# A change to a kernel

A Trainium2 kernel in Tile. Each change is traced through the code before it is run; then its result is given, and at the end why.

## The inputs

From the reference program:

~~~python
D_MODEL = 1024
BATCH = 1
SEQ = 512
DEPTH = 2
HEAD_DIM = 64
SB_HEADS = 8
SB_WIDTH = SB_HEADS * HEAD_DIM
NSA_HEADS = 8
NSA_KV_HEADS = 2
NSA_GROUP = NSA_HEADS // NSA_KV_HEADS
NSA_WIDTH = NSA_HEADS * HEAD_DIM
NSA_KV_WIDTH = NSA_KV_HEADS * HEAD_DIM
NSA_BRANCHES = 3
CMP_LEN = 32
CMP_STRIDE = 16
CMP_HIDDEN = 256
SEL_BLOCK = 64
SEL_TOP_N = 8
WINDOW = 512
Q_BLOCK = 128
ROPE_THETA = 10000.0
NORM_EPS = 1e-6
FORCED_BONUS = 1e4
NEG_INF = -1e30
IN_SPLITS = (SB_WIDTH, SB_WIDTH, SB_WIDTH, SB_WIDTH,
             NSA_WIDTH,
             NSA_KV_WIDTH, NSA_KV_WIDTH,
             NSA_KV_WIDTH, NSA_KV_WIDTH,
             NSA_KV_WIDTH, NSA_KV_WIDTH,
             NSA_BRANCHES * NSA_HEADS,
             NSA_WIDTH,
             D_MODEL, D_MODEL)
N_IN = 4 * SB_WIDTH + NSA_WIDTH + 6 * NSA_KV_WIDTH + NSA_BRANCHES * NSA_HEADS + NSA_WIDTH + 2 * D_MODEL
kernel_name = 'hybrid_stickbreak_nsa_block'
_drawn_inputs = setup_inputs
def setup_inputs(seed: int = 0) -> dict:
    key = jax.random.key(seed)
    ks = jax.random.split(key, 14)
    f32 = jnp.float32
    x = jax.random.normal(ks[0], (BATCH, SEQ, D_MODEL), f32)
    offsets = jax.random.randint(ks[1], (BATCH, 1), 0, SEQ, dtype=jnp.int32)
    positions = (jnp.arange(SEQ, dtype=jnp.int32)[None, :] + offsets).astype(jnp.int32)
    norm_g = 1.0 + 0.02 * jax.random.normal(ks[2], (DEPTH, D_MODEL), f32)
    w_in = jax.random.normal(ks[3], (DEPTH, D_MODEL, N_IN), f32) * D_MODEL ** -0.5
    q_norm_g = 1.0 + 0.02 * jax.random.normal(ks[4], (DEPTH, HEAD_DIM), f32)
    k_norm_g = 1.0 + 0.02 * jax.random.normal(ks[5], (DEPTH, NSA_BRANCHES, HEAD_DIM), f32)
    cmp_pe = 0.1 * jax.random.normal(ks[6], (DEPTH, 2, CMP_LEN, HEAD_DIM), f32)
    cmp_w1 = jax.random.normal(ks[7], (DEPTH, 2, CMP_LEN * HEAD_DIM, CMP_HIDDEN), f32) * (CMP_LEN * HEAD_DIM) ** -0.5
    cmp_b1 = 0.01 * jax.random.normal(ks[8], (DEPTH, 2, CMP_HIDDEN), f32)
    cmp_w2 = jax.random.normal(ks[9], (DEPTH, 2, CMP_HIDDEN, HEAD_DIM), f32) * CMP_HIDDEN ** -0.5
    w_up_a = jax.random.normal(ks[10], (DEPTH, SB_WIDTH, D_MODEL), f32) * SB_WIDTH ** -0.5
    w_up_b = jax.random.normal(ks[11], (DEPTH, NSA_WIDTH, D_MODEL), f32) * NSA_WIDTH ** -0.5
    w_out = jax.random.normal(ks[12], (DEPTH, D_MODEL, D_MODEL), f32) * D_MODEL ** -0.5
    return {'x': x, 'positions': positions, 'norm_g': norm_g, 'w_in': w_in,
            'q_norm_g': q_norm_g, 'k_norm_g': k_norm_g, 'cmp_pe': cmp_pe,
            'cmp_w1': cmp_w1, 'cmp_b1': cmp_b1, 'cmp_w2': cmp_w2,
            'w_up_a': w_up_a, 'w_up_b': w_up_b, 'w_out': w_out}
def setup_inputs(seed=0):
    import zlib
    import numpy as np
    out = dict(_drawn_inputs(seed))
    spreads = {}
    factors = {'norm_g': 5.504, 'q_norm_g': 8.0, 'k_norm_g': 8.0, 'cmp_pe': 4.383, 'cmp_b1': 8.0}
    for name, (base, spread) in spreads.items():
        noise = np.random.default_rng([zlib.crc32(name.encode()), seed]).standard_normal(out[name].shape)
        drawn = base * np.exp(spread * noise) if base else spread * noise
        out[name] = __import__('jax').numpy.asarray(drawn.astype(out[name].dtype))
    for name, factor in factors.items():
        out[name] = (out[name] * factor).astype(out[name].dtype)
    return out
~~~

## The kernel

This version passes the check below. Parts that the changes do not touch are left out, as marked.

~~~python
import math
from contextlib import ExitStack
import numpy as np
import concourse.bass as bass
import concourse.tile as tile
from concourse import mybir
from concourse._compat import with_exitstack
from concourse.masks import make_identity
F32 = mybir.dt.float32
F32R = mybir.dt.float32r
BF16 = mybir.dt.bfloat16
I32 = mybir.dt.int32
AF = mybir.ActivationFunctionType
ALU = mybir.AluOpType
AX = mybir.AxisListType
PSUM = bass.MemoryType.PSUM
P = 128
S = 512
D = 1024
KD = D // P
NT = S // P
DEPTH = 2
NIN = 5912
HD = 64
C_SQ, C_SK, C_SV, C_SZ, C_NQ = 0, 512, 1024, 1536, 2048
C_KC, C_VC, C_KS, C_VS, C_KW, C_VW = 2560, 2688, 2816, 2944, 3072, 3200
C_NG, C_NZ, C_GA, C_GB = 3328, 3352, 3864, 4888
NCMP = 31
EPS = 1e-6
NEG = -1e30
VN = 280
@with_exitstack
def kernel_body(
    ctx: ExitStack,
    tc: tile.TileContext,
    x: bass.AP,
# ... lines 37 to 51 left out
):
    nc = tc.nc
    V, A, T, G = nc.vector, nc.scalar, nc.tensor, nc.gpsimd
    cp = ctx.enter_context(tc.tile_pool(name="cp", bufs=1))
    hp = ctx.enter_context(tc.tile_pool(name="hp", bufs=KD))
    wraw = ctx.enter_context(tc.tile_pool(name="wraw", bufs=3))
    wsp = ctx.enter_context(tc.tile_pool(name="wsp", bufs=3))
    zp = ctx.enter_context(tc.tile_pool(name="zp", bufs=4))
    wk = ctx.enter_context(tc.tile_pool(name="wk", bufs=4))
    ps = ctx.enter_context(tc.tile_pool(name="ps", bufs=1, space=PSUM))
    dram = ctx.enter_context(tc.tile_pool(name="dr", bufs=1, space=bass.MemoryType.DRAM))
    def bank(tag, bufs):
        return ps.tile([P, 512], F32, tag=tag, name=tag, bufs=bufs)
    def acc_bank():
        return bank("acc", 2)
    def s_bank():
        return bank("S", 4)
    def o_bank():
        return bank("o", 2)
    def t_bank():
        return s_bank()
    cst = cp.tile([P, 34], F32, name="cst")
    nc.sync.dma_start(cst, consts_in)
    pos_i = wk.tile([P, 512], I32, tag="wk", name="pos_i")
    nc.sync.dma_start(pos_i, positions[0:1, :].to_broadcast([P, S]))
    identf = cp.tile([P, P], F32, name="identf")
    make_identity(nc, identf)
    identb = cp.tile([P, P], BF16, name="identb")
    V.tensor_copy(identb, identf)
    onesf = cp.tile([P, P], F32, name="onesf")
    V.memset(onesf, 1.0)
    blk = cp.tile([P, P], F32, name="blk")
# ... lines 84 to 86 left out
    nones = cp.tile([P, P], F32R, name="nones")
    V.tensor_scalar(nones, onesf, -1.0, None, op0=ALU.mult)
    scr = wk.tile([P, P], F32, tag="wk", name="scr")
    G.affine_select(scr, onesf, pattern=[[-1, P]], compare_op=ALU.is_ge, fill=0.0, base=0, channel_multiplier=1)
    ntri = cp.tile([P, P], F32R, name="ntri")
    V.tensor_scalar(ntri, scr, -1.0, None, op0=ALU.mult)
    zero = wk.tile([P, P], F32, tag="wk", name="zero")
    V.memset(zero, 0.0)
    mk_sb = cp.tile([P, P], BF16, name="mk_sb")
    mtmp = wk.tile([P, P], F32, tag="wk", name="mtmp")
    G.affine_select(mtmp, zero, pattern=[[1, P]], compare_op=ALU.is_gt, fill=NEG, base=0, channel_multiplier=-1)
    V.tensor_copy(mk_sb, mtmp)
    mk_n = cp.tile([P, 2, P], BF16, name="mk_n")
    mtmp2 = wk.tile([P, P], F32, tag="wk", name="mtmp2")
# ... lines 101 to 103 left out
    mk_c = cp.tile([P, NT, 32], F32, name="mk_c")
# ... lines 105 to 109 left out
    valid = cp.tile([P, NT], F32, name="valid")
    V.memset(valid, 1.0)
    G.affine_select(valid, valid, pattern=[[P, NT]], compare_op=ALU.is_ge, fill=0.0, base=-31, channel_multiplier=1)
    eps_t = cp.tile([P, 1], F32, name="eps_t")
    V.memset(eps_t, EPS)
    halfpi = cp.tile([P, 1], F32, name="halfpi")
    V.memset(halfpi, math.pi / 2)
    smin = wk.tile([32, 2, HD], F32, tag="wk", name="smin")
# ... lines 118 to 123 left out
    pein = wk.tile([P, 2, HD], F32, tag="wk", name="pein")
    for a in range(2):
        nc.sync.dma_start(pein[:, a], cmp_pe.rearrange("l a c d -> (l a c) d"))
    cols = cp.tile([P, 32], F32, name="cols")
    pt = t_bank()
# ... lines 129 to 132 left out
    pe_t = cp.tile([P, DEPTH, 2, 32], F32, name="pe_t")
    pt = t_bank()
# ... lines 135 to 140 left out
    MAGIC = 12582912.0
    def sincos(ang, kt, sin_t, cos_t, sgn):
        V.tensor_scalar(kt, ang, 1.0 / (2 * math.pi), MAGIC, op0=ALU.mult, op1=ALU.add)
        V.tensor_scalar(kt, kt, MAGIC, None, op0=ALU.subtract)
        for c in (C1, C2, C3):
            V.scalar_tensor_tensor(ang, kt, -c, ang, op0=ALU.mult, op1=ALU.add)
        V.tensor_scalar(ang, ang, -3.1415925, 3.1415925, op0=ALU.max, op1=ALU.min)
        A.activation(sin_t, ang, AF.Sin, scale=sgn)
        A.activation(kt, ang, AF.Abs)
        A.activation(cos_t, kt, AF.Sin, bias=halfpi[:kt.shape[0]], scale=-1.0)
    cos_t = cp.tile([P, S], F32, name="cos_t")
    sin_t = cp.tile([P, S], F32, name="sin_t")
    ang = wk.tile([P, S], F32, tag="wk", name="ang")
    kt = wk.tile([P, S], F32, tag="wk", name="kt")
# ... lines 155 to 157 left out
    mpos_i = cp.tile([HD, 32], I32, name="mpos_i")
# ... lines 159 to 162 left out
    mpos = cp.tile([HD, 32], F32, name="mpos")
    V.tensor_copy(mpos, mpos_i)
    mp1 = cp.tile([HD, 1], F32, name="mp1")
    V.tensor_reduce(mp1, mpos, axis=AX.X, op=ALU.add)
    V.tensor_scalar(mp1, mp1, 1.0 / 32, None, op0=ALU.mult)
    mang = cp.tile([HD, 32], F32, name="mang")
    mkt = cp.tile([HD, 32], F32, name="mkt")
    cos_m = cp.tile([HD, 32], F32, name="cos_m")
    sin_m = cp.tile([HD, 32], F32, name="sin_m")
    V.tensor_scalar(mang, cst[:HD, 2:34], mp1, None, op0=ALU.mult)
    sincos(mang, mkt, sin_m, cos_m, 1.0)
    vcz = cp.tile([P, 2, P], F32, name="vcz")
    V.memset(vcz, 0.0)
    xs = [dram.tile([KD, P, S], F32, name=f"xs{l}") for l in range(depth)]
    r_bc = cp.tile([P, S], F32, name="r_bc")
    r_col = cp.tile([P, NT], F32, name="r_col")
    class H:
        pass
    def load_exp_ln():
        ld = tc.keep_in_program_order(A.preload_act_table_set("natural_log_exp_and_others"))
    def sigmoid(dst, src):
        A.activation(dst, src, AF.Sigmoid)
        with tc.high_priority():
            load_exp_ln()
    def finish_r(hs):
        pr = acc_bank()
        T.matmul(pr, onesf, hs.ssq, start=True, stop=True)
        y0 = wk.tile([P, S], F32, tag="wk", name="ry0")
        yy = wk.tile([P, S], F32, tag="wk", name="ryy")
        A.activation(y0, pr, AF.Ln, bias=eps_t, scale=1.0 / D)
        A.activation(y0, y0, AF.Exp, scale=-0.5)
        A.activation(yy, y0, AF.Square)
        vv = wk.tile([P, S], F32, tag="wk", name="rvv")
# ... lines 196 to 199 left out
        pt = t_bank()
# ... lines 201 to 203 left out
    def x_block(hs, l, k, xk):
        nc.sync.dma_start(xs[l][k], xk)
        sq = wk.tile([P, S], F32, tag="wk", name="xsq")
# ... lines 207 to 211 left out
        hh = hp.tile([P, S], F32R, tag="hh", name="hh")
        hl = hp.tile([P, S], F32R, tag="hl", name="hl")
        gc = cols[:, l * KD + k:l * KD + k + 1]
        A.activation(hh, xk, AF.Copy, scale=gc)
        V.scalar_tensor_tensor(hl, xk, gc, hh.bitcast(F32), op0=ALU.mult, op1=ALU.subtract)
        hs.hh.append(hh)
        hs.hl.append(hl)
    def new_h():
        hs = H()
        hs.hh, hs.hl = [], []
        hs.ssq = cp.tile([P, S], F32, tag="ssq", name="ssq")
        return hs
    def raw_tile():
        return wraw.tile([P, 1120], F32, tag="raw", name="raw")
    def split(raw, n):
        hi = wsp.tile([P, 1120], F32R, tag="hi", name="whi")
        lo = wsp.tile([P, 1120], F32R, tag="lo", name="wlo")
        A.activation(hi[:, :n], raw[:, :n], AF.Copy)
        V.tensor_sub(lo[:, :n], raw[:, :n], hi[:, :n].bitcast(F32))
        return hi[:, :n], lo[:, :n]
    def gemm(po, wh, wl, ah, al, start=True, stop=True):
        n = len(ah)
        for k in range(n):
            T.matmul(po, wh[:, k], ah[k], start=start and k == 0, stop=False)
            T.matmul(po, wh[:, k], al[k], start=False, stop=False)
        for k in range(n):
            T.matmul(po, wl[:, k], ah[k], start=False, stop=stop and k == n - 1)
    def w_cols(l, c, pair=False):
        raw = raw_tile()
        rv = raw[:, :1024].rearrange("p (k c) -> p k c", k=KD)
        wv = w_in[l].rearrange("(k p) c -> p k c", p=P)
        if pair:
            for g in range(2):
                nc.sync.dma_start(rv[:, :, g * HD:(g + 1) * HD], wv[:, :, c + 256 * g:c + 256 * g + HD])
        else:
            nc.sync.dma_start(rv, wv[:, :, c:c + P])
        hi, lo = split(raw, 1024)
        return hi.rearrange("p (k c) -> p k c", k=KD), lo.rearrange("p (k c) -> p k c", k=KD)
    def proj(hs, l, c, pair=False):
        wh, wl = w_cols(l, c, pair)
        po = acc_bank()
        gemm(po, wh, wl, hs.hh, hs.hl)
        return po
    def proj_tok(hs, l, pieces, evac):
        n = sum(m for _, m in pieces)
        halves = []
        for half in range(2):
            raw = raw_tile()
            rv = raw[:, :4 * n].rearrange("p (k c) -> p k c", k=4)
            wv = w_in[l][half * 512:(half + 1) * 512].rearrange("(k p) c -> p k c", p=P)
            o = 0
            for c, m in pieces:
                nc.sync.dma_start(rv[:, :, o:o + m], wv[:, :, c:c + m])
                o += m
            hi, lo = split(raw, 4 * n)
            halves.append((hi.rearrange("p (k c) -> p k c", k=4), lo.rearrange("p (k c) -> p k c", k=4)))
        for i in range(NT):
            po = acc_bank()
            sl = slice(i * P, (i + 1) * P)
            for k in range(KD):
                wh, wl = halves[k // 4]
                hh, hl = hs.hh[k][:, sl], hs.hl[k][:, sl]
                T.matmul(po[:, :n], hh, wh[:, k % 4], start=k == 0, stop=False)
                T.matmul(po[:, :n], hh, wl[:, k % 4], start=False, stop=False)
                T.matmul(po[:, :n], hl, wh[:, k % 4], start=False, stop=k == KD - 1)
            evac(i, po)
            yield
    def wkt(name):
        return wk.tile([P, S], F32, tag="wk", name=name)
# ... lines 281 to 288 left out
        A.activation(y0, pm, AF.Ln, bias=eps_t)
        A.activation(y0, y0, AF.Exp, scale=-0.5)
        yy = sq
        A.activation(yy, y0, AF.Square)
        V.scalar_tensor_tensor(yy, pm, EPS, yy, op0=ALU.add, op1=ALU.mult)
        V.scalar_tensor_tensor(yy, yy, -3.0, y0, op0=ALU.add, op1=ALU.mult)
        V.scalar_tensor_tensor(xq, xq, gcol, yy, op0=ALU.mult, op1=ALU.mult)
# ... lines 296 to 303 left out
    def stack_q(X, q):
        for g in range(2):
            a, b = slice(g * HD, (g + 1) * HD), slice((1 - g) * HD, (2 - g) * HD)
            A.activation(X[a, g], q[a], AF.Copy)
            V.tensor_sub(X[b, g], q[a], X[a, g].bitcast(F32))
    load_exp_ln()
    xin = ctx.enter_context(ExitStack())
    xp = xin.enter_context(tc.tile_pool(name="xp", bufs=1))
    x_sb = xp.tile([P, NT, D], F32, name="x_sb")
    for i in range(NT):
        nc.sync.dma_start(x_sb[:, i], x[0, i * P:(i + 1) * P, :])
    hs = new_h()
    for k in range(KD):
        po = acc_bank()
# ... lines 318 to 323 left out
    xin.close()
    def drain(g):
        for _ in g:
            pass
    def weave(mains, fills, nm, nf):
        mains, fills = list(mains), list(fills)
        done = 0
        step = 0
        while mains:
            for g in list(mains):
                if next(g, "end") == "end":
                    mains.remove(g)
                    continue
                step += 1
                while fills and done * nm < step * nf:
                    if next(fills[0], "end") == "end":
                        fills.pop(0)
                    else:
                        done += 1
        for g in fills:
            drain(g)
    for l in range(depth):
        yt = [None] * 4
        with ExitStack() as lc:
            at = lc.enter_context(tc.tile_pool(name=f"at{l}", bufs=1, reuse_waits="tile"))
            sb_in, n_in = {}, {}
            vS = at.tile([P, NT, 512], F32, name="vS")
            kN1 = [at.tile([P, NT, 2, P], F32R, name=f"kN1{g}") for g in range(2)]
            kN2 = at.tile([P, NT, 2, P], F32R, name="kN2")
            vN = at.tile([P, NT, VN], F32, name="vN")
            gkc = at.tile([HD, HD], F32, name="gkc")
            nc.sync.dma_start(gkc, k_norm_g[l, 0:1].to_broadcast([HD, HD]))
            kC1 = at.tile([P, HD], F32R, name="kC1")
            kC2 = at.tile([P, HD], F32R, name="kC2")
            f_t = [at.tile([P, 8, P], F32, tag="P", name=f"f_t{hf}", bufs=3) for hf in range(2)]
            f_v = [f.rearrange("p k (a g c) -> p k a g c", a=2, g=2) for f in f_t]
            for f in f_v:
                V.memset(f[:, :, :, :, NCMP:], 0.0)
            def prep_vs():
                for c in range(2):
                    def evac_s(i, po):
                        A.activation(vS[:, i, c * 256:(c + 1) * 256], po[:, :256], AF.Copy, scale=r_col[:, i:i + 1])
                    yield from proj_tok(hs, l, [(C_SV + c * 256, 256)], evac_s)
            def prep_cmp():
                for a, c in ((0, C_KC), (1, C_VC)):
                    po = proj(hs, l, c)
                    ct = wkt("ct")
                    V.tensor_mul(ct, po, r_bc)
                    for g in range(2):
                        gs = slice(g * HD, (g + 1) * HD)
                        pe_v = pe_t[gs, l, a].rearrange("p (k t) -> p k t", t=2)
                        for t in range(2):
                            src = ct[gs].rearrange("p (c k t) -> p k t c", k=8, t=2)
                            for hf in range(2):
                                V.tensor_tensor(
                                    f_v[hf][t * HD:(t + 1) * HD, :, a, g, 0:NCMP],
                                    src[:, :, t, hf:hf + NCMP],
                                    pe_v[:, hf * 8:(hf + 1) * 8, t:t + 1].to_broadcast([HD, 8, NCMP]),
                                    op=ALU.add)
                    yield
            def prep_k():
                for b, c in ((0, C_KS), (1, C_KW)):
                    po = proj(hs, l, c)
                    kk = wkt("kk")
                    norm_rope(po, cols[:, 18 + 3 * l + 1 + b:18 + 3 * l + 2 + b], kk)
                    kv = kk.rearrange("p (i k) -> p i k", i=NT)
                    for g in range(2):
                        for h in range(2):
                            A.activation(kN1[g][h * HD:(h + 1) * HD, :, b], kv[g * HD:(g + 1) * HD], AF.Copy)
                        gs = slice(g * HD, (g + 1) * HD)
                        V.tensor_sub(kN2[gs, :, b], kv[gs], kN1[g][gs, :, b].bitcast(F32))
                    yield
            def prep_vn():
                def evac_n(i, po):
                    A.activation(vN[:, i], po[:, :VN], AF.Copy, scale=r_col[:, i:i + 1])
                yield from proj_tok(hs, l, [(C_VS, 128), (C_VW, 152)], evac_n)
                sigmoid(vN[:, :, 256:], vN[:, :, 256:])
            def prep_mlp():
                b1t = wk.tile([P, 256], F32, tag="wk", name="b1t")
                w2t = at.tile([P, 2, 2, HD], F32, name="w2t")
# ... lines 404 to 407 left out
                for q in range(4):
                    wm = []
                    for a in range(2):
                        raw = raw_tile()
                        rv = raw[:, :1024].rearrange("p (k c) -> p k c", k=4)
                        nc.sync.dma_start(rv, cmp_w1[l, a, q * 512:(q + 1) * 512].rearrange("(k p) c -> p k c", p=P))
                        wm.append(rv)
                    yield
                    for k in range(4):
                        kc = q * 4 + k
                        for a in range(2):
                            T.matmul(po[a * HD:(a + 1) * HD, :256], f_t[kc // 8][:, kc % 8, a * HD:(a + 1) * HD], wm[a][:, k],
                                     start=kc == 0, stop=kc == 15)
                u1 = at.tile([P, 256], F32, tag="e", name="u1", bufs=2)
                s1 = at.tile([P, 256], F32, tag="e", name="s1", bufs=2)
                V.tensor_add(u1, po[:, :256], b1t)
                sigmoid(s1, u1)
                V.tensor_mul(u1, u1, s1)
                pt = t_bank()
                for t in range(2):
                    T.transpose(pt[:, t * P:(t + 1) * P], u1[:, t * P:(t + 1) * P], identf)
                ht = at.tile([P, 2, P], F32, tag="w", name="ht", bufs=2)
                V.tensor_copy(ht.rearrange("p t c -> p (t c)"), pt[:, :256])
                pt = t_bank()
                for t in range(2):
                    T.matmul(pt[0:HD, 0:HD], ht[:, t, 0:HD], w2t[:, 0, t], start=t == 0, stop=t == 1)
                kc_t = at.tile([HD, HD], F32, name="kc_t")
                V.tensor_copy(kc_t, pt[0:HD, 0:HD])
                hv2 = at.tile([P, 2, 2, HD], F32, tag="w", name="hv2", bufs=2)
                for t in range(2):
                    V.tensor_copy(hv2[:, t], ht[:, t:t + 1, HD:P].to_broadcast([P, 2, HD]))
                pt = t_bank()
                for t in range(2):
                    T.matmul(pt[:, 0:HD], hv2[:, t].rearrange("p a c -> p (a c)"), w2t[:, 1, t], start=t == 0, stop=t == 1)
                for i2 in range(2):
                    for g in range(2):
                        rs = slice(i2 * HD + g * 32, i2 * HD + g * 32 + 32)
                        V.tensor_copy(vcz[rs, i2, g * HD:(g + 1) * HD], pt[rs, 0:HD])
                ksq = at.tile([HD, HD], F32, name="ksq")
                ksv = at.tile([HD, 4], F32, name="ksv")
                A.activation(ksq, kc_t, AF.Square, accum_out=ksv[:, 0:1])
                V.tensor_scalar(ksv[:, 0:1], ksv[:, 0:1], 1.0 / HD, EPS, op0=ALU.mult, op1=ALU.add)
                A.activation(ksv[:, 1:2], ksv[:, 0:1], AF.Ln)
                A.activation(ksv[:, 1:2], ksv[:, 1:2], AF.Exp, scale=-0.5)
                V.tensor_mul(ksv[:, 2:3], ksv[:, 1:2], ksv[:, 1:2])
                V.tensor_mul(ksv[:, 2:3], ksv[:, 2:3], ksv[:, 0:1])
# ... lines 454 to 456 left out
                kr = at.tile([HD, 2, HD], F32, name="kr")
# ... lines 458 to 463 left out
                V.tensor_copy(kr[:, 1], kr[:, 0])
                pt = t_bank()
                T.transpose(pt[:, 0:HD], kr.rearrange("p a d -> p (a d)"), identf[0:HD, 0:HD])
                A.activation(kC1, pt[:, 0:HD], AF.Copy)
                V.tensor_sub(kC2, pt[:, 0:HD], kC1.bitcast(F32))
                V.memset(kC2[HD:P, 0:32].bitcast(F32), 0.0)
                V.memset(kC2[0:HD, 32:HD].bitcast(F32), 0.0)
            def proj_sb(j):
                R = H()
                R.sX = at.tile([P, 2, S], F32R, tag="sX", name="sX", bufs=2)
                R.sK1 = at.tile([P, 2, S], F32R, tag="sK1", name="sK1", bufs=2)
                R.sK2 = at.tile([P, S], F32R, tag="sK2", name="sK2", bufs=2)
                po = proj(hs, l, C_SQ + j * P)
                q = wkt("q")
                V.scalar_tensor_tensor(q, po, 0.125, r_bc, op0=ALU.mult, op1=ALU.mult)
                stack_q(R.sX, q)
                yield
                po = proj(hs, l, C_SK + j * P)
                kk = wkt("kk")
                V.tensor_mul(kk, po, r_bc)
                for g in range(2):
                    gs = slice(g * HD, (g + 1) * HD)
                    for h in range(2):
                        A.activation(R.sK1[h * HD:(h + 1) * HD, g], kk[gs], AF.Copy)
                    V.tensor_sub(R.sK2[gs], kk[gs], R.sK1[gs, g].bitcast(F32))
                sb_in[j] = R
                yield
            def proj_nq(j):
                nX = at.tile([P, 2, S], F32R, tag="nX", name="nX", bufs=2)
                po = proj(hs, l, C_NQ + j * HD, pair=True)
                q = wkt("nq")
                norm_rope(po, cols[:, 16 + l:17 + l], q)
                stack_q(nX, q)
                n_in[j] = nX
                yield
            def proj_z(j):
                y = zp.tile([P, 2, S], F32, tag="y", name="y")
                for b, (c, pr) in enumerate(((C_SZ + j * P, False), (C_NZ + j * HD, True))):
                    po = proj(hs, l, c, pair=pr)
                    V.tensor_mul(y[:, b], po, r_bc)
                    if b == 1:
                        sg = at.tile([P, 2, S], F32, tag="P", name="sg", bufs=3)
                        sigmoid(sg, y)
                        V.tensor_mul(y, y, sg)
                    yield
                yt[j] = y
            def sb_pair(j):
                R = sb_in[j]
                o = o_bank()
                sph, spl = {}, {}
                for kb in range(NT - 1, -1, -1):
                    n = S - kb * P
                    ks = slice(kb * P, (kb + 1) * P)
                    zb = []
                    for h in range(2):
                        gs = slice(h * HD, (h + 1) * HD)
                        z = s_bank()
                        zb.append(z)
                        T.matmul(z[:, :n], R.sK1[:, h, ks], R.sX[:, h, kb * P:], start=True, stop=False)
                        T.matmul(z[:, :n], R.sK2[gs, ks], R.sX[gs, h, kb * P:], start=False, stop=False)
                        T.matmul(z[:, :P], identb, mk_sb, start=False, stop=True)
                    yield
                    for h in range(2):
                        gs = slice(h * HD, (h + 1) * HD)
                        z = zb[h]
                        e = at.tile([P, S], F32, tag="e", name="e", bufs=2)
                        A.activation(e[:, :n], z[:, :n], AF.Abs)
                        A.activation(e[:, :n], e[:, :n], AF.Exp, scale=-1.0)
                        A.activation(e[:, :n], e[:, :n], AF.Ln, bias=1.0)
                        V.scalar_tensor_tensor(e[:, :n], z[:, :n], 0.0, e[:, :n], op0=ALU.max, op1=ALU.add)
                        sph[h, kb] = at.tile([P, n], F32R, tag=f"sph{kb}", name="sph", bufs=2 if kb else 1)
                        spl[h, kb] = at.tile([P, n], F32R, tag=f"spl{kb}", name="spl", bufs=2 if kb else 1)
                        A.activation(sph[h, kb], e[:, :n], AF.Copy)
                        V.tensor_sub(spl[h, kb], e[:, :n], sph[h, kb].bitcast(F32))
                        for kk in range(NT - 1, kb - 1, -1):
                            w = ntri if kk == kb else nones
                            off = (kk - kb) * P
                            for t in (sph, spl):
                                T.matmul(z[:, off:n], w, t[h, kk], start=False, stop=kk == kb and t is spl,
                                         skip_group_check=True)
                        w = at.tile([P, S], F32, tag="w", name="w", bufs=2)
                        A.activation(w[:, :n], z[:, :n], AF.Exp)
                        T.matmul(o[gs, kb * P:], vS[:, kb, (2 * j + h) * HD:(2 * j + h + 1) * HD], w[:, :n],
                                 start=kb == NT - 1, stop=kb == 0, skip_group_check=True)
                        yield
                oa[j] = o
            def nsa_round(j):
                nX = n_in[j]
                pc = s_bank()
                pcv = pc[:, :256].rearrange("p (i g c) -> p i g c", i=NT, g=2)
                for i in range(NT):
                    qs = slice(i * P, (i + 1) * P)
                    for g in range(2):
                        gs = slice(g * HD, (g + 1) * HD)
                        T.matmul(pcv[:, i, g], nX[:, g, qs], kC1[:, g * 32:(g + 1) * 32],
                                 start=True, stop=False, skip_group_check=True)
                        T.matmul(pcv[:, i, g], nX[:, g, qs], kC2[:, g * 32:(g + 1) * 32],
                                 start=False, stop=True, skip_group_check=True)
                sc = at.tile([P, NT, 2, 32], F32, tag="sc", name="sc", bufs=1)
                st = at.tile([P, 3, NT, 2], F32, tag="st", name="st", bufs=2)
                V.tensor_tensor(sc, pcv, mk_c[:, :, None, :].to_broadcast([P, NT, 2, 32]), op=ALU.add)
                V.tensor_reduce(st[:, 0], sc, axis=AX.X, op=ALU.max)
                V.tensor_sub(sc, sc, st[:, 0, :, :, None].to_broadcast([P, NT, 2, 32]))
                A.activation(sc, sc, AF.Exp)
                V.tensor_reduce(st[:, 1], sc, axis=AX.X, op=ALU.add)
                V.reciprocal(st[:, 2], st[:, 1])
                gcmp = vN[:, :, 256:264].rearrange("p i (g r) -> p i g r", g=2)[:, :, :, j]
                V.tensor_mul(st[:, 2], st[:, 2], gcmp)
                V.tensor_mul(st[:, 2], st[:, 2], valid[:, :, None].to_broadcast([P, NT, 2]))
                V.tensor_mul(sc, sc, st[:, 2, :, :, None].to_broadcast([P, NT, 2, 32]))
                pt = s_bank()
                scf = sc.rearrange("p i g c -> p (i g c)")
                for t in range(2):
                    T.transpose(pt[:, t * P:(t + 1) * P], scf[:, t * P:(t + 1) * P], identf)
                pcT = at.tile([P, 2, P], F32, tag="pcT", name="pcT", bufs=1)
                A.activation(pcT.rearrange("p t q -> p (t q)"), pt[:, :256], AF.Copy)
                o = o_bank()
                yield
                for i in range(NT):
                    T.matmul(o[:, i * P:(i + 1) * P], vcz[:, i % 2], pcT[:, i // 2],
                             start=i == 0, stop=False, skip_group_check=True)
                for i in range(NT):
                    qs = slice(i * P, (i + 1) * P)
                    nk = i + 1
                    halves = [(0, min(2, nk))] + ([(2, nk)] if nk > 2 else [])
                    nh = len(halves)
                    pr = [at.tile([P, NT, 2, P], F32, tag="P", name="pr", bufs=3) for _ in range(2)]
                    mx = at.tile([P, 2, 2, 2], F32, tag="mx", name="mx", bufs=3)
                    dn = at.tile([P, 2, 2, 2], F32, tag="dn", name="dn", bufs=3)
                    rc = at.tile([P, 2, 2], F32, tag="rc", name="rc", bufs=3)
                    for g in range(2):
                        gs = slice(g * HD, (g + 1) * HD)
                        sbk = []
                        for a, b in halves:
                            sp = s_bank()
                            w = (b - a) * 256
                            diag = b == nk
                            T.matmul(sp[:, :w], nX[:, g, qs],
                                     kN1[g][:, a:b].rearrange("p k t c -> p (k t c)"), start=True, stop=False)
                            T.matmul(sp[:, :w], nX[gs, g, qs],
                                     kN2[gs, a:b].rearrange("p k t c -> p (k t c)"), start=False, stop=not diag)
                            if diag:
# ... lines 606 to 610 left out
                        if nh == 2:
                            V.tensor_tensor(mx[:, 0, g], mx[:, 0, g], mx[:, 1, g], op=ALU.min)
                        for hf, (a, b) in enumerate(halves):
                            for t in range(2):
                                A.activation(pr[g][:, a:b, t], sbk[hf][:, t], AF.Exp, bias=mx[:, 0, g, t:t + 1],
                                             accum_out=dn[:, hf, g, t:t + 1])
                        if nh == 2:
                            V.tensor_add(dn[:, 0, g], dn[:, 0, g], dn[:, 1, g])
                        V.reciprocal(rc[:, g], dn[:, 0, g])
                        V.tensor_mul(rc[:, g], rc[:, g],
                                     vN[:, i, 264:280].rearrange("p (t g r) -> p t g r", t=2, g=2)[:, :, g, j])
                        for t in range(2):
                            V.tensor_scalar(pr[g][:, :nk, t], pr[g][:, :nk, t], rc[:, g, t:t + 1], None, op0=ALU.mult)
                    yield
                    for kb in range(nk):
                        pt = s_bank()
                        ptv = pt.rearrange("p (g t q) -> p g t q", g=2, t=2)
                        for g in range(2):
                            for t in range(2):
                                T.transpose(ptv[:, g, t], pr[g][:, kb, t], identf)
                        pT = at.tile([P, 2, 2, P], F32, tag="pT", name="pT", bufs=2)
                        if kb % 2 == 0:
                            A.activation(pT.rearrange("p g t q -> p (g t q)"), pt, AF.Copy)
                        else:
                            V.tensor_copy(pT.rearrange("p g t q -> p (g t q)"), pt)
                        for t in range(2):
                            for g in range(2):
                                T.matmul(o[g * HD:(g + 1) * HD, qs], vN[:, kb, t * P + g * HD:t * P + (g + 1) * HD],
                                         pT[:, g, t], start=False, stop=kb == nk - 1 and t == 1,
                                         skip_group_check=True)
                yield
                ob[j] = o
            oa, ob = {}, {}
            def fin(d, b, j):
                V.tensor_mul(yt[j][:, b], yt[j][:, b], d[j])
            drain(prep_vs())
            drain(proj_sb(0))
            weave([sb_pair(0)], [proj_sb(1), prep_k(), prep_cmp(), proj_z(0)], 12, 8)
            fin(oa, 0, 0)
            weave([sb_pair(1)], [prep_vn(), prep_mlp(), proj_nq(0), proj_z(1)], 12, 12)
            fin(oa, 0, 1)
            drain(proj_sb(2))
            weave([sb_pair(2), nsa_round(0)], [proj_sb(3), proj_nq(1), proj_z(2)], 18, 5)
            fin(oa, 0, 2)
            fin(ob, 1, 0)
            weave([sb_pair(3), nsa_round(1)], [proj_nq(2), proj_nq(3), proj_z(3)], 18, 4)
            fin(oa, 0, 3)
            fin(ob, 1, 1)
            weave([nsa_round(2)], [], 6, 0)
            fin(ob, 1, 2)
            weave([nsa_round(3)], [], 6, 0)
            fin(ob, 1, 3)
        with ExitStack() as lc:
            up = lc.enter_context(tc.tile_pool(name=f"up{l}", bufs=1, reuse_waits="tile"))
            last = l == depth - 1
            yh, yl = [], []
            for b in range(2):
                for j in range(4):
                    th = up.tile([P, S], F32R, name=f"yh{b}{j}")
                    tl = up.tile([P, S], F32R, name=f"yl{b}{j}")
                    A.activation(th, yt[j][:, b], AF.Copy)
                    V.tensor_sub(tl, yt[j][:, b], th.bitcast(F32))
                    yh.append(th)
                    yl.append(tl)
            mh, ml = [], []
            for m in range(KD):
                sg = up.tile([P, 2, S], F32, tag="sgu", name="sgu", bufs=2)
# ... lines 678 to 697 left out
                th = up.tile([P, S], F32R, name=f"mh{m}")
                tl = up.tile([P, S], F32R, name=f"ml{m}")
# ... lines 700 to 705 left out
            for n in range(KD):
# ... lines 707 to 711 left out
                xo = up.tile([P, S], F32, tag="xo", name="xo", bufs=2)
                nc.sync.dma_start(xo, xs[l][n])
                gemm(po, hi.rearrange("p (k c) -> p k c", k=KD), lo.rearrange("p (k c) -> p k c", k=KD), mh, ml)
                xk = up.tile([P, S], F32, tag="xk", name="xk", bufs=2)
# ... lines 716 to 718 left out
                else:
# ... lines 720 to 722 left out
                    xo2 = up.tile([P, NT, P], F32, tag="xo2", name="xo2", bufs=2)
# ... lines 724 to 729 left out
_INS = ['x', 'positions', 'norm_g', 'w_in', 'q_norm_g', 'k_norm_g', 'cmp_pe', 'cmp_w1', 'cmp_b1', 'cmp_w2',
        'w_up_a', 'w_up_b', 'w_out']
_OUTS = [((1, S, D), 'float32')]
def shape_constants():
    inv = (10000.0 ** (-np.arange(32) / 32.0)).astype(np.float32)
    c = np.zeros((P, 34), np.float32)
    c[:, 0] = inv[np.arange(P) % 32]
    c[:, 1] = np.where(np.arange(P) % HD < 32, -1.0, 1.0)
    c[:, 2:] = inv
    return c
def kernel(**inputs):
# ... lines 741 to 745 left out
    for name, a in given:
        arrays[f"in_{name}_dram"] = a
        args.append(nc.dram_tensor(f"in_{name}_dram", a.shape, mybir.dt.from_np(a.dtype), kind="ExternalInput").ap())
    for i, (shape, dtype) in enumerate(_OUTS):
        dt = mybir.dt.from_np(np.dtype(dtype))
        args.append(nc.dram_tensor(f"out_{i}_dram", shape, dt, kind="ExternalOutput").ap())
# ... lines 752 to 756 left out
~~~

## The check

Each version is built for the chip and then run in the instruction-level simulator with its race detector on. The run must end, and the outputs must be finite and agree with the reference within bounds. A version can fail by a data race, a semaphore race, a deadlock, NaN or inf, wrong values, a read of memory that it has not written, or a refusal by the build. The simulator fills memory that was never written with NaN and refuses most reads of bytes that still belong to an earlier tile. Tile gives a tile its slot at its first write; tiles of one tag take their slots in the order in which the code first writes them, while other ready work may be reordered; a deadlock over slots is found when the kernel is built. The race detector takes semaphore waits and drains, with what follows from them, as order. Queue order serves between TensorE's matmuls and transposes, except in the row-tile case below; on another engine it does not order a compute instruction's write after an earlier compute instruction's read, whatever the distance. It also counts as data races, when nothing orders them, two engines on one PSUM bank and 32-partition quadrant, reads included; two matmuls from different row tiles of one tiling mode into one bank and quadrant; and two Pool instructions in which different Q7 cores both read or both write the same 16 partitions, the cores being counted from each operand's start partition. A wait on an engine's compute instruction covers its earlier compute instructions. Most reads of SBUF or PSUM bytes last written under another tensor's name are refused, padding included.

## Change 1, to the kernel above

~~~diff
--- before.py
+++ after.py
@@ -29,6 +29,8 @@
 EPS = 1e-6
 NEG = -1e30
 VN = 280
+BOOST_W = 600
+BOOST_A = 400
 @with_exitstack
 def kernel_body(
     ctx: ExitStack,
@@ -67,9 +69,9 @@
     def s_bank():
         return bank("S", 4)
     def o_bank():
-        return bank("o", 2)
+        return bank("o", 1)
     def t_bank():
-        return s_bank()
+        return bank("tp", 1)
     cst = cp.tile([P, 34], F32, name="cst")
     nc.sync.dma_start(cst, consts_in)
     pos_i = wk.tile([P, 512], I32, tag="wk", name="pos_i")
@@ -226,8 +228,9 @@
     def split(raw, n):
         hi = wsp.tile([P, 1120], F32R, tag="hi", name="whi")
         lo = wsp.tile([P, 1120], F32R, tag="lo", name="wlo")
-        A.activation(hi[:, :n], raw[:, :n], AF.Copy)
-        V.tensor_sub(lo[:, :n], raw[:, :n], hi[:, :n].bitcast(F32))
+        with tc.high_priority(offset=BOOST_W):
+            A.activation(hi[:, :n], raw[:, :n], AF.Copy)
+            V.tensor_sub(lo[:, :n], raw[:, :n], hi[:, :n].bitcast(F32))
         return hi[:, :n], lo[:, :n]
     def gemm(po, wh, wl, ah, al, start=True, stop=True):
         n = len(ah)
@@ -347,7 +350,6 @@
         with ExitStack() as lc:
             at = lc.enter_context(tc.tile_pool(name=f"at{l}", bufs=1, reuse_waits="tile"))
             sb_in, n_in = {}, {}
-            vS = at.tile([P, NT, 512], F32, name="vS")
             kN1 = [at.tile([P, NT, 2, P], F32R, name=f"kN1{g}") for g in range(2)]
             kN2 = at.tile([P, NT, 2, P], F32R, name="kN2")
             vN = at.tile([P, NT, VN], F32, name="vN")
@@ -355,15 +357,14 @@
             nc.sync.dma_start(gkc, k_norm_g[l, 0:1].to_broadcast([HD, HD]))
             kC1 = at.tile([P, HD], F32R, name="kC1")
             kC2 = at.tile([P, HD], F32R, name="kC2")
-            f_t = [at.tile([P, 8, P], F32, tag="P", name=f"f_t{hf}", bufs=3) for hf in range(2)]
+            f_t = [at.tile([P, 8, P], F32, tag="nX", name=f"f_t{hf}", bufs=2) for hf in range(2)]
             f_v = [f.rearrange("p k (a g c) -> p k a g c", a=2, g=2) for f in f_t]
             for f in f_v:
                 V.memset(f[:, :, :, :, NCMP:], 0.0)
-            def prep_vs():
-                for c in range(2):
-                    def evac_s(i, po):
-                        A.activation(vS[:, i, c * 256:(c + 1) * 256], po[:, :256], AF.Copy, scale=r_col[:, i:i + 1])
-                    yield from proj_tok(hs, l, [(C_SV + c * 256, 256)], evac_s)
+            def prep_vs(c):
+                def evac_s(i, po):
+                    A.activation(vS[:, i, c * 256:(c + 1) * 256], po[:, :256], AF.Copy, scale=r_col[:, i:i + 1])
+                yield from proj_tok(hs, l, [(C_SV + c * 256, 256)], evac_s)
             def prep_cmp():
                 for a, c in ((0, C_KC), (1, C_VC)):
                     po = proj(hs, l, c)
@@ -418,22 +419,22 @@
                         for a in range(2):
                             T.matmul(po[a * HD:(a + 1) * HD, :256], f_t[kc // 8][:, kc % 8, a * HD:(a + 1) * HD], wm[a][:, k],
                                      start=kc == 0, stop=kc == 15)
-                u1 = at.tile([P, 256], F32, tag="e", name="u1", bufs=2)
-                s1 = at.tile([P, 256], F32, tag="e", name="s1", bufs=2)
+                u1 = px.tile([P, 256], F32, tag="e", name="u1", bufs=2)
+                s1 = px.tile([P, 256], F32, tag="e", name="s1", bufs=2)
                 V.tensor_add(u1, po[:, :256], b1t)
                 sigmoid(s1, u1)
                 V.tensor_mul(u1, u1, s1)
                 pt = t_bank()
                 for t in range(2):
                     T.transpose(pt[:, t * P:(t + 1) * P], u1[:, t * P:(t + 1) * P], identf)
-                ht = at.tile([P, 2, P], F32, tag="w", name="ht", bufs=2)
+                ht = px.tile([P, 2, P], F32, tag="w", name="ht", bufs=2)
                 V.tensor_copy(ht.rearrange("p t c -> p (t c)"), pt[:, :256])
                 pt = t_bank()
                 for t in range(2):
                     T.matmul(pt[0:HD, 0:HD], ht[:, t, 0:HD], w2t[:, 0, t], start=t == 0, stop=t == 1)
                 kc_t = at.tile([HD, HD], F32, name="kc_t")
                 V.tensor_copy(kc_t, pt[0:HD, 0:HD])
-                hv2 = at.tile([P, 2, 2, HD], F32, tag="w", name="hv2", bufs=2)
+                hv2 = px.tile([P, 2, 2, HD], F32, tag="w", name="hv2", bufs=2)
                 for t in range(2):
                     V.tensor_copy(hv2[:, t], ht[:, t:t + 1, HD:P].to_broadcast([P, 2, HD]))
                 pt = t_bank()
@@ -470,9 +471,9 @@
                 V.memset(kC2[0:HD, 32:HD].bitcast(F32), 0.0)
             def proj_sb(j):
                 R = H()
-                R.sX = at.tile([P, 2, S], F32R, tag="sX", name="sX", bufs=2)
-                R.sK1 = at.tile([P, 2, S], F32R, tag="sK1", name="sK1", bufs=2)
-                R.sK2 = at.tile([P, S], F32R, tag="sK2", name="sK2", bufs=2)
+                R.sX = px.tile([P, 2, S], F32R, tag="sX", name="sX", bufs=2)
+                R.sK1 = px.tile([P, 2, S], F32R, tag="sK1", name="sK1", bufs=2)
+                R.sK2 = px.tile([P, S], F32R, tag="sK2", name="sK2", bufs=2)
                 po = proj(hs, l, C_SQ + j * P)
                 q = wkt("q")
                 V.scalar_tensor_tensor(q, po, 0.125, r_bc, op0=ALU.mult, op1=ALU.mult)
@@ -497,16 +498,16 @@
                 n_in[j] = nX
                 yield
             def proj_z(j):
-                y = zp.tile([P, 2, S], F32, tag="y", name="y")
+                zt = py.tile([P, 2, S], F32, tag="P", name="zt", bufs=5)
                 for b, (c, pr) in enumerate(((C_SZ + j * P, False), (C_NZ + j * HD, True))):
                     po = proj(hs, l, c, pair=pr)
-                    V.tensor_mul(y[:, b], po, r_bc)
-                    if b == 1:
-                        sg = at.tile([P, 2, S], F32, tag="P", name="sg", bufs=3)
-                        sigmoid(sg, y)
-                        V.tensor_mul(y, y, sg)
+                    V.tensor_mul(zt[:, b], po, r_bc)
                     yield
-                yt[j] = y
+                sg = py.tile([P, 2, S], F32, tag="P", name="sg", bufs=5)
+                sigmoid(sg, zt)
+                V.tensor_mul(zt, zt, sg)
+                V.tensor_mul(yt[j][:, 0], yt[j][:, 0], zt[:, 0])
+                V.tensor_mul(yt[j][:, 1], zt[:, 1], ob[j])
             def sb_pair(j):
                 R = sb_in[j]
                 o = o_bank()
@@ -526,13 +527,13 @@
                     for h in range(2):
                         gs = slice(h * HD, (h + 1) * HD)
                         z = zb[h]
-                        e = at.tile([P, S], F32, tag="e", name="e", bufs=2)
-                        A.activation(e[:, :n], z[:, :n], AF.Abs)
-                        A.activation(e[:, :n], e[:, :n], AF.Exp, scale=-1.0)
+                        e = px.tile([P, S], F32, tag="e", name="e", bufs=2)
+                        V.tensor_scalar(e[:, :n], z[:, :n], 20.0, None, op0=ALU.min)
+                        A.activation(e[:, :n], e[:, :n], AF.Exp)
                         A.activation(e[:, :n], e[:, :n], AF.Ln, bias=1.0)
-                        V.scalar_tensor_tensor(e[:, :n], z[:, :n], 0.0, e[:, :n], op0=ALU.max, op1=ALU.add)
-                        sph[h, kb] = at.tile([P, n], F32R, tag=f"sph{kb}", name="sph", bufs=2 if kb else 1)
-                        spl[h, kb] = at.tile([P, n], F32R, tag=f"spl{kb}", name="spl", bufs=2 if kb else 1)
+                        V.tensor_tensor(e[:, :n], z[:, :n], e[:, :n], op=ALU.max)
+                        sph[h, kb] = px.tile([P, n], F32R, tag=f"sph{kb}", name="sph", bufs=2 if kb else 1)
+                        spl[h, kb] = px.tile([P, n], F32R, tag=f"spl{kb}", name="spl", bufs=2 if kb else 1)
                         A.activation(sph[h, kb], e[:, :n], AF.Copy)
                         V.tensor_sub(spl[h, kb], e[:, :n], sph[h, kb].bitcast(F32))
                         for kk in range(NT - 1, kb - 1, -1):
@@ -541,12 +542,14 @@
                             for t in (sph, spl):
                                 T.matmul(z[:, off:n], w, t[h, kk], start=False, stop=kk == kb and t is spl,
                                          skip_group_check=True)
-                        w = at.tile([P, S], F32, tag="w", name="w", bufs=2)
+                        w = px.tile([P, S], F32, tag="w", name="w", bufs=2)
                         A.activation(w[:, :n], z[:, :n], AF.Exp)
                         T.matmul(o[gs, kb * P:], vS[:, kb, (2 * j + h) * HD:(2 * j + h + 1) * HD], w[:, :n],
                                  start=kb == NT - 1, stop=kb == 0, skip_group_check=True)
                         yield
-                oa[j] = o
+                y = zp.tile([P, 2, S], F32, tag="y", name="y")
+                A.activation(y[:, 0], o, AF.Copy)
+                yt[j] = y
             def nsa_round(j):
                 nX = n_in[j]
                 pc = s_bank()
@@ -559,8 +562,8 @@
                                  start=True, stop=False, skip_group_check=True)
                         T.matmul(pcv[:, i, g], nX[:, g, qs], kC2[:, g * 32:(g + 1) * 32],
                                  start=False, stop=True, skip_group_check=True)
-                sc = at.tile([P, NT, 2, 32], F32, tag="sc", name="sc", bufs=1)
-                st = at.tile([P, 3, NT, 2], F32, tag="st", name="st", bufs=2)
+                sc = py.tile([P, NT, 2, 32], F32, tag="sc", name="sc", bufs=1)
+                st = py.tile([P, 3, NT, 2], F32, tag="st", name="st", bufs=2)
                 V.tensor_tensor(sc, pcv, mk_c[:, :, None, :].to_broadcast([P, NT, 2, 32]), op=ALU.add)
                 V.tensor_reduce(st[:, 0], sc, axis=AX.X, op=ALU.max)
                 V.tensor_sub(sc, sc, st[:, 0, :, :, None].to_broadcast([P, NT, 2, 32]))
@@ -571,11 +574,11 @@
                 V.tensor_mul(st[:, 2], st[:, 2], gcmp)
                 V.tensor_mul(st[:, 2], st[:, 2], valid[:, :, None].to_broadcast([P, NT, 2]))
                 V.tensor_mul(sc, sc, st[:, 2, :, :, None].to_broadcast([P, NT, 2, 32]))
-                pt = s_bank()
+                pt = t_bank()
                 scf = sc.rearrange("p i g c -> p (i g c)")
                 for t in range(2):
                     T.transpose(pt[:, t * P:(t + 1) * P], scf[:, t * P:(t + 1) * P], identf)
-                pcT = at.tile([P, 2, P], F32, tag="pcT", name="pcT", bufs=1)
+                pcT = py.tile([P, 2, P], F32, tag="pcT", name="pcT", bufs=1)
                 A.activation(pcT.rearrange("p t q -> p (t q)"), pt[:, :256], AF.Copy)
                 o = o_bank()
                 yield
@@ -587,10 +590,10 @@
                     nk = i + 1
                     halves = [(0, min(2, nk))] + ([(2, nk)] if nk > 2 else [])
                     nh = len(halves)
-                    pr = [at.tile([P, NT, 2, P], F32, tag="P", name="pr", bufs=3) for _ in range(2)]
-                    mx = at.tile([P, 2, 2, 2], F32, tag="mx", name="mx", bufs=3)
-                    dn = at.tile([P, 2, 2, 2], F32, tag="dn", name="dn", bufs=3)
-                    rc = at.tile([P, 2, 2], F32, tag="rc", name="rc", bufs=3)
+                    pr = [py.tile([P, NT, 2, P], F32, tag="P", name="pr", bufs=5) for _ in range(2)]
+                    mx = py.tile([P, 2, 2, 2], F32, tag="mx", name="mx", bufs=3)
+                    dn = py.tile([P, 2, 2, 2], F32, tag="dn", name="dn", bufs=3)
+                    rc = py.tile([P, 2, 2], F32, tag="rc", name="rc", bufs=3)
                     for g in range(2):
                         gs = slice(g * HD, (g + 1) * HD)
                         sbk = []
@@ -623,12 +626,12 @@
                             V.tensor_scalar(pr[g][:, :nk, t], pr[g][:, :nk, t], rc[:, g, t:t + 1], None, op0=ALU.mult)
                     yield
                     for kb in range(nk):
-                        pt = s_bank()
+                        pt = t_bank()
                         ptv = pt.rearrange("p (g t q) -> p g t q", g=2, t=2)
                         for g in range(2):
                             for t in range(2):
                                 T.transpose(ptv[:, g, t], pr[g][:, kb, t], identf)
-                        pT = at.tile([P, 2, 2, P], F32, tag="pT", name="pT", bufs=2)
+                        pT = py.tile([P, 2, 2, P], F32, tag="pT", name="pT", bufs=3)
                         if kb % 2 == 0:
                             A.activation(pT.rearrange("p g t q -> p (g t q)"), pt, AF.Copy)
                         else:
@@ -640,26 +643,28 @@
                                          skip_group_check=True)
                 yield
                 ob[j] = o
-            oa, ob = {}, {}
-            def fin(d, b, j):
-                V.tensor_mul(yt[j][:, b], yt[j][:, b], d[j])
-            drain(prep_vs())
-            drain(proj_sb(0))
-            weave([sb_pair(0)], [proj_sb(1), prep_k(), prep_cmp(), proj_z(0)], 12, 8)
-            fin(oa, 0, 0)
-            weave([sb_pair(1)], [prep_vn(), prep_mlp(), proj_nq(0), proj_z(1)], 12, 12)
-            fin(oa, 0, 1)
-            drain(proj_sb(2))
-            weave([sb_pair(2), nsa_round(0)], [proj_sb(3), proj_nq(1), proj_z(2)], 18, 5)
-            fin(oa, 0, 2)
-            fin(ob, 1, 0)
-            weave([sb_pair(3), nsa_round(1)], [proj_nq(2), proj_nq(3), proj_z(3)], 18, 4)
-            fin(oa, 0, 3)
-            fin(ob, 1, 1)
-            weave([nsa_round(2)], [], 6, 0)
-            fin(ob, 1, 2)
-            weave([nsa_round(3)], [], 6, 0)
-            fin(ob, 1, 3)
+            ob = {}
+            def attend(g):
+                with tc.high_priority(offset=BOOST_A):
+                    drain(g)
+            with ExitStack() as lx:
+                px = lx.enter_context(tc.tile_pool(name=f"px{l}", bufs=1, reuse_waits="tile"))
+                vS = px.tile([P, NT, 512], F32, name="vS")
+                drain(proj_sb(0))
+                drain(prep_vs(0))
+                fills = [[proj_sb(1), prep_vs(1), prep_k()], [proj_sb(2), prep_cmp(), prep_vn()],
+                         [proj_sb(3), prep_mlp(), proj_nq(0)], [proj_nq(1)]]
+                for j in range(4):
+                    attend(sb_pair(j))
+                    for f in fills[j]:
+                        drain(f)
+            with ExitStack() as ly:
+                py = ly.enter_context(tc.tile_pool(name=f"py{l}", bufs=1, reuse_waits="tile"))
+                for j in range(4):
+                    attend(nsa_round(j))
+                    drain(proj_z(j))
+                    if j < 2:
+                        drain(proj_nq(j + 2))
         with ExitStack() as lc:
             up = lc.enter_context(tc.tile_pool(name=f"up{l}", bufs=1, reuse_waits="tile"))
             last = l == depth - 1
~~~

### Trace

1. Hunks in order.
 - Constants `BOOST_W`, `BOOST_A` are added.
 - PSUM: tag "o" goes from 2 banks to 1, and `t_bank` gets its own tag "tp" with 1 bank.
 - `split` runs its two instructions at raised priority.
 - `vS` leaves pool `at`; `f_t` moves from tag "P" to tag "nX" (2 slots).
 - `prep_vs` takes `c`.
 - `u1`, `s1`, `ht`, `hv2`, `sX`, `sK1`, `sK2`, `e`, `sph`, `spl`, `w` move to `px`.
 - `proj_z` uses `zt` and `sg` in `py` and performs the final products.
 - `sb_pair` has a new softplus and copies `o` into `y[:, 0]`.
 - `nsa_round` tiles move to `py`; its transposes use `t_bank`; "P" has 5 slots, "pT" 3.
 - The weaves become sequential drains inside `px`, then `py`.

2. PSUM space: acc 2 + S 4 + o 1 + tp 1 = 8 banks of 2 KiB, which is all 16 KiB per partition and no more. It fits.

3. Does one "o" bank deadlock? `sb_pair(0)` first writes `o` at kb=3, and `A.activation(y[:, 0], o, AF.Copy)` is its last access, before `sb_pair(1)` starts. `nsa_round(0)` writes `o` and `proj_z(0)` reads `ob[0]` before `nsa_round(1)` is traced. At j=3 the same holds. At most one is live in the printed code, and every release precedes the next first write in program order. Closed.

4. Does one "tp" bank deadlock? In `prep_mlp` each `pt` is read out (`ht`, `kc_t`, the `vcz` copies, `kC1`/`kC2`) before the next is written. In `nsa_round`, `pt` goes to `pcT`, and then one `pt` per kb goes to `pT`. One is live at a time. Some of the lines of `norm_rope`, `finish_r` and the up phase that might use these tags are left out.

5. S banks: `sb_pair` holds two `z`; `nsa_round` holds `pc`, then at most two `sp` per g. Four suffice.

6. Tag "nX": both `f_t` tiles (8·128·4 = 4096 B, as `nX` is 2·512·4) take both slots through the first memsets. Their last reads are the matmuls of `prep_mlp`. The first `nX` is in `proj_nq(0)`, which follows `prep_mlp()` in `fills[2]`. `proj_nq(1)` in `fills[3]` takes the other slot. `proj_nq(2)` is traced after `nsa_round(0)`, the last reader of `n_in[0]`, and `proj_nq(3)` after `nsa_round(1)`. No cycle. All of `f_t` is written: column 31 by memset, 0..30 by `prep_cmp` for both a, g, t and hf, and `prep_cmp` is in `fills[1]`, before `prep_mlp`.

7. `vS`: does any reader precede its writer? Columns read are (2j+h)·64: j=0 reads 0..127, j=1 reads 128..255, j=2 reads 256..383, j=3 reads 384..511. `prep_vs(0)` writes 0..255 before `sb_pair(0)`; `prep_vs(1)` writes 256..511 in `fills[0]`, before `sb_pair(2)`. Raised priority cannot overtake a tracked read-after-write. Python names also resolve: `vS`, `px` and `py` are bound before the generators using them are drained, and `ob` is bound before `proj_z` runs.

8. Other producers: `proj_sb(1)`, `(2)`, `(3)` each come one round ahead of their `sb_pair`; `prep_k` fills `kN1`/`kN2`, `prep_vn` fills `vN`, and `prep_mlp` fills `kC1`/`kC2`/`vcz`, all before `nsa_round(0)`. Live `sX` tiles never exceed two, since `proj_sb(2)` follows `sb_pair(1)`.

9. Softplus: does the new form overflow or differ? It computes min(z, 20), exp, ln(1+·), then max with z. For z = -1e30: exp gives 0, ln 1 = 0, max gives 0, as before. For z = 0: ln 2. For z = 18: ln(1+6.6e7) is about 18. For z = 50: the capped branch gives about 20, and max picks 50. The largest Ln argument is about 4.9e8, finite. The Trainium skill gives measured exp error up to 165 ULP, about 2e-5 relative, which becomes at most about 2e-5 absolute after Ln; the old form carried errors of similar size. No inf or NaN arises.

10. Legality and hazards there: `V.tensor_scalar(e, z, 20.0, ...)` and `V.tensor_tensor(e, z, e, max)` read one PSUM tensor each, within the skill's PSUM rule of one PSUM tensor input for VectorE. The ScalarE Exp and Ln between work on SBUF `e`. The following matmuls into `z` come after both VectorE reads through tracked same-bank dependencies, so no collision follows.

11. `sb_pair` output: `start=kb == NT - 1` at kb=3 clears the bank's bits for the written quadrants. At kb=2 columns 256..383 have clear bits and are overwritten, while 384..511 accumulate. Last, kb=0 covers all 512. Thus `o` is fully written when copied to `y[:, 0]`; h=0 and h=1 use quadrants 0-1 and 2-3. The accumulation is unchanged.

12. `proj_z`: `zt[:, 0]` and `zt[:, 1]` are both written before `sigmoid(sg, zt)`. Then `y[:, 0] = o_a · zt[:, 0]` and `y[:, 1] = zt[:, 1] · ob`; the old order gave the same product z·sigmoid(z)·o. `y[:, 1]` was never written earlier, and its only earlier reference is this write. `V.tensor_mul(yt[j][:, 1], zt[:, 1], ob[j])` has one PSUM input. The "y" tag needs four slots per layer, and the next layer's writes follow the up phase's reads.

13. Activation tables: could boosted Exp or Ln fall between a Sigmoid and `load_exp_ln`? The skill states a compiler pass places a load before each activation that needs one, so this costs time and does not by itself alter values. That reordering was possible in the woven code too.

14. Slots of the moved tags: "P" in `py` has at most `pr[0]`, `pr[1]` live in a round, then `zt` and `sg`; five suffice. "e" holds `u1`, `s1` or one or two `e`; "w" likewise. `sph0` and `spl0` with one slot: h=0's matmuls precede h=1's write. `sph[h, kb]` for kb 1..3 has two slots for two heads, released before the next pair.

15. Space: `px` holds 8192 + 8192 + 8192 + 4096 + 4096 + 4096 + 16384 = 53248 B, all formerly in `at`. `py` is about 29 KB and opens after `px` closes. "P" (12288 B) left `at`, so the peak shrinks.

16. Could the boosted `split` block? `hi`/`lo` have three slots in code order. Each slot's release is the matmuls of an earlier product, whose operands come from still earlier code. The oldest unscheduled instruction always has its slots obtainable, so priority changes alone create no cycle. `px` bytes reused by `py` rest on tracked release waits, and every `py` tile is written before it is read.

17. Weighing: no fault follows from the printed lines. The riskiest new access is `V.tensor_mul(yt[j][:, 1], zt[:, 1], ob[j])` on the single "o" bank; it is closed because `drain(proj_z(j))` precedes the next `attend(nsa_round(j))`. Residual doubt is left-out bank use in the up phase and the helpers. The forecast is a pass.

Verdict before the run: it passes the check (chance of passing: 77 in 100).

### Result

The version passed the check.

## Why change 1 passed

A near version produced NaN or inf:

~~~text
NonfiniteError: dt.float32@S_565_set:[[512, 128], [1, 128]]_acted has 13 nonfinite elements, 0.079345703125%
~~~

From that version to this one:

~~~diff
--- before.py
+++ after.py
@@ -529,6 +529,6 @@
                         z = zb[h]
                         e = px.tile([P, S], F32, tag="e", name="e", bufs=2)
-                        A.activation(e[:, :n], z[:, :n], AF.Exp)
-                        V.tensor_scalar(e[:, :n], e[:, :n], 2.0 ** 26, None, op0=ALU.min)
+                        V.tensor_scalar(e[:, :n], z[:, :n], 20.0, None, op0=ALU.min)
+                        A.activation(e[:, :n], e[:, :n], AF.Exp)
                         A.activation(e[:, :n], e[:, :n], AF.Ln, bias=1.0)
                         V.tensor_tensor(e[:, :n], z[:, :n], e[:, :n], op=ALU.max)
~~~

The place most easily broken is the new softplus in `sb_pair`. The old lines took `AF.Abs` first and then `AF.Exp` with `scale=-1.0`, so the exponential never exceeded 1. The new form exponentiates z itself.

The line that keeps it right is `V.tensor_scalar(e[:, :n], z[:, :n], 20.0, None, op0=ALU.min)`, placed before `A.activation(e[:, :n], e[:, :n], AF.Exp)`. The Exp result is then at most about 4.9e8, and Ln is finite. For z above 20 the `ALU.max` line restores z; the true softplus differs from z there by at most about 2e-9. Masked scores near -1e30 give 0.

The near version had the cap after Exp: `op0=ALU.min` with `2.0 ** 26`. That bounds what Ln reads, but not what Exp produces. fp32 exp overflows above about 88.7. The message names an `S` tensor, `_acted`, of 128 by 128: 13 of 16384 elements, 0.0793%. An `S` tile read by an activation with n = 128 fits `z` at kb = 3. The message does not name the instruction, but the two versions differ only in the cap, where it stands and its value, and every other activation on an `S` tile gets nearly the same finite operands in both, so the site is the uncapped first Exp. The deciding rule comes from the check and the message: a non-finite value on the way fails, even if a later min would remove it. What the chip would do with the near version is not run.

The trace in hindsight. The forecast was right. Step 9 decided it: it puts min(z, 20) before exp and bounds the Ln argument at about 4.9e8. Recounted: `px` is 53248 B, `py` about 29 KB, PSUM 8 banks, and 165 ULP is about 2e-5 relative.

Step 17 ranked the single "o" bank as the riskiest access; the near run shows the placement of the cap was at least as delicate. Step 16 rests on a general claim about slots and priority, and steps 4 and 17 leave the left-out helper and up-phase lines open. The pass settles those doubts for the build and the simulator only.

To carry over. When a softplus is rewritten to exponentiate the score itself, check that the clamp stands before the Exp, since this check rejects an inf on the way even where a later min would bound it.
